# A change to a kernel

A Trainium2 kernel in Tile. Each change is traced through the code before it is run; then its result is given, and at the end why.

## The inputs

From the reference program:

~~~python
D_MODEL = 1024
BATCH = 1
SEQ = 512
DEPTH = 1
N_Q_HEADS = 16
N_KV_HEADS = 4
HEAD_DIM = 64
WINDOW = 128
ATTN_BLOCK = 128
ATTN_Q = N_Q_HEADS * HEAD_DIM
ATTN_KV = N_KV_HEADS * HEAD_DIM
SSM_EXPAND = 2
D_INNER = SSM_EXPAND * D_MODEL
SSM_HEAD_DIM = 64
N_SSM_HEADS = D_INNER // SSM_HEAD_DIM
N_SSM_GROUPS = 4
HEADS_PER_GROUP = N_SSM_HEADS // N_SSM_GROUPS
D_STATE = 128
CONV_WIDTH = 4
CHUNK = 128
CONV_DIM = D_INNER + 2 * N_SSM_GROUPS * D_STATE
OFF_Q = 0
OFF_K = OFF_Q + ATTN_Q
OFF_V = OFF_K + ATTN_KV
OFF_Z = OFF_V + ATTN_KV
OFF_XBC = OFF_Z + D_INNER
OFF_DT = OFF_XBC + CONV_DIM
OFF_GA = OFF_DT + N_SSM_HEADS
OFF_GS = OFF_GA + D_MODEL
D_IN_PROJ = OFF_GS + D_MODEL
D_FF = 2816
FFN_RES_WEIGHT = 0.5
LN_EPS = 1e-5
RMS_EPS = 1e-5
DEEPNORM_ALPHA = (2.0 * DEPTH) ** 0.25
DEEPNORM_BETA = (8.0 * DEPTH) ** -0.25
kernel_name = "hybrid_swa_sink_ssd_macaron_deepnorm"
_first_inputs = setup_inputs
_narrow_inputs = setup_inputs
~~~

The reference program's inputs, by name, type and shape:

~~~text
x: float32 [1, 512, 1024]
ffn1_w_gate: float32 [1, 1024, 2816]
ffn1_w_up: float32 [1, 1024, 2816]
ffn1_w_down: float32 [1, 2816, 1024]
ln1_g: float32 [1, 1024]
ln1_b: float32 [1, 1024]
w_in: float32 [1, 1024, 8736]
conv_w: float32 [1, 4, 3072]
conv_b: float32 [1, 3072]
dt_bias: float32 [1, 32]
a_log: float32 [1, 32]
d_skip: float32 [1, 32]
ssm_norm_w: float32 [1, 2048]
sinks: float32 [1, 16]
w_attn_branch: float32 [1, 1024, 1024]
w_ssm_branch: float32 [1, 2048, 1024]
w_out: float32 [1, 1024, 1024]
ln2_g: float32 [1, 1024]
ln2_b: float32 [1, 1024]
ffn2_w_gate: float32 [1, 1024, 2816]
ffn2_w_up: float32 [1, 1024, 2816]
ffn2_w_down: float32 [1, 2816, 1024]
ln3_g: float32 [1, 1024]
ln3_b: float32 [1, 1024]
~~~

## The kernel

This version passes the check below.

~~~python
import math
from contextlib import ExitStack
import concourse.bass as bass
import concourse.tile as tile
from concourse import mybir
from concourse._compat import with_exitstack
from concourse.masks import make_identity
F32 = mybir.dt.float32
F32R = mybir.dt.float32r
AF = mybir.ActivationFunctionType
ALU = mybir.AluOpType
P = 128
NT = 4
SEQ = 512
DM = 1024
DFF = 2816
NFF = DFF // P
NKV = 4
HD = 64
NG = 4
HPG = 8
NH = 32
OFF_K = 1024
OFF_V = 1280
OFF_Z = 1536
OFF_XBC = 3584
OFF_DT = 6656
OFF_GA = 6688
OFF_GS = 7712
ALPHA = 2.0 ** 0.25
LN_EPS = 1e-5
RMS_EPS = 1e-5
MASKED = -3.0e38
@with_exitstack
def hybrid_layer(
    ctx: ExitStack,
    tc: tile.TileContext,
    x, f1g, f1u, f1d, ln1g, ln1b, w_in, conv_w, conv_b, dt_bias, a_log, d_skip, norm_w, sinks,
    w_attn, w_ssm, w_out, ln2g, ln2b, f2g, f2u, f2d, ln3g, ln3b, out,
):
    nc = tc.nc
    x, out = x[0], out[0]
    f1g, f1u, f1d, f2g, f2u, f2d = (w[0] for w in (f1g, f1u, f1d, f2g, f2u, f2d))
    w_in, w_attn, w_ssm, w_out = (w[0] for w in (w_in, w_attn, w_ssm, w_out))
    keep = ctx.enter_context(tc.tile_pool(name="keep", bufs=1))
    wp = ctx.enter_context(tc.tile_pool(name="wp", bufs=4))
    psum = ctx.enter_context(tc.tile_pool(name="psum", bufs=4, space=bass.MemoryType.PSUM))
    dram = ctx.enter_context(tc.tile_pool(name="dram", bufs=1, space=bass.MemoryType.DRAM))
    def acc(name="acc"):
        return psum.tile([P, 512], F32, tag="acc", name=name)
    def sm(name="sm"):
        return psum.tile([P, 512], F32, tag="sm", name=name)
    def f(ap):
        return ap.bitcast(F32)
    heads = keep.tile([P, 3, NH], F32, name="heads")
    dtB, aB, dB = (heads[:, i] for i in range(3))
    ident = keep.tile([P, P], F32, name="ident")
    make_identity(nc, ident)
    ones = keep.tile([P, P], F32, name="ones")
    nc.vector.memset(ones, 1.0)
    upper = keep.tile([P, P], F32, name="upper")
    nc.gpsimd.affine_select(upper, ones, [[1, P]], ALU.is_ge, 0.0, base=0, channel_multiplier=-1)
    lower = keep.tile([P, P], F32, name="lower")
    nc.gpsimd.affine_select(lower, ones, [[-1, P]], ALU.is_gt, 0.0, base=0, channel_multiplier=1)
    lower_r = keep.tile([P, P], F32R, name="lower_r")
    nc.vector.tensor_copy(lower_r, lower)
    quarter = keep.tile([P, P], F32, name="quarter")
    nc.vector.tensor_scalar_mul(quarter, upper, 0.25)
    band = keep.tile([P, 2, P], F32, name="band")
    nc.vector.memset(band, 0.0)
    nc.gpsimd.affine_select(band[:, 0], band[:, 0], [[1, P]], ALU.is_gt, MASKED, base=0, channel_multiplier=-1)
    nc.gpsimd.affine_select(band[:, 1], band[:, 1], [[-1, P]], ALU.is_ge, MASKED, base=0, channel_multiplier=1)
    cols = keep.tile([P, 128], F32, name="cols")
    mhalf = cols[:, 120:124]
    nc.vector.memset(mhalf, -0.5)
    xT = keep.tile([P, 8, 2, SEQ], F32R, name="xT")
    x1d = dram.tile([SEQ, DM], F32, name="x1d")
    x2d = dram.tile([SEQ, DM], F32, name="x2d")
    m1d = dram.tile([8, P, SEQ], F32, name="m1d")
    gad = dram.tile([8, P, SEQ], F32, name="gad")
    gsd = dram.tile([8, P, SEQ], F32, name="gsd")
    def split_w(raw, n, shape, pool=None, own=0):
        h = (pool or wp).tile([P, 1024], F32R, tag="wh", name="wh", bufs=own or 4)
        l = (pool or wp).tile([P, 1024], F32R, tag="wl", name="wl", bufs=own or 4)
        nc.scalar.copy(h[:, :n], raw[:, :n])
        nc.vector.tensor_tensor(l[:, :n], raw[:, :n], f(h[:, :n]), ALU.subtract)
        a = shape[0]
        return (h[:, :n].rearrange("p (a b) -> p a b", a=a), l[:, :n].rearrange("p (a b) -> p a b", a=a))
    def fetch_w(*srcs):
        raw = wp.tile([P, 1024], F32, tag="raw", name="raw", bufs=3)
        a = srcs[0].shape[1]
        b = sum(s.shape[2] for s in srcs)
        rv = raw[:, :a * b].rearrange("p (a b) -> p a b", a=a)
        at = 0
        for s in srcs:
            nc.sync.dma_start(rv[:, :, at:at + s.shape[2]], s)
            at += s.shape[2]
        return raw, a * b, (a, b)
    def load_w(*srcs, pool=None, own=0):
        return split_w(*fetch_w(*srcs), pool=pool, own=own)
    def wcols(w, r0, nk, c0, n):
        return w[r0:r0 + nk * P, c0:c0 + n].rearrange("(k p) c -> p k c", p=P)
    cur = {}
    def mm3(ps, lh, ll, rh, rl, start, stop):
        nc.tensor.matmul(ps, lh, rh, start=start, stop=False)
        nc.tensor.matmul(ps, lh, rl, start=False, stop=False)
        cur["mm"] = nc.tensor.matmul(ps, ll, rh, start=False, stop=stop)
    def gemm_T(w, act, kk, col=0, ps=None, tok=slice(0, SEQ)):
        ps = ps or acc()
        wh, wl = w
        n = len(kk)
        for i, k in enumerate(kk):
            mm3(ps[:, tok], wh[:, i, col:col + P], wl[:, i, col:col + P], act[:, k, 0, tok], act[:, k, 1, tok], i == 0, i == n - 1)
        return ps
    def row_bcast(pool, vec, n, name):
        t = pool.tile([P, n], F32, name=name)
        nc.gpsimd.dma_start(t, vec.partition_broadcast(P))
        return t
    def split_act(dst, ps):
        a = nc.scalar.copy(dst[0], ps)
        b = nc.vector.tensor_tensor(dst[1], ps, f(dst[0]), ALU.subtract)
        return a.ins, b.ins
    def to_xT(t, b, r):
        ps = sm()
        for j in range(4):
            nc.tensor.transpose(ps[:, j * P:(j + 1) * P], r[:, j * P:(j + 1) * P], ident)
        d = xT[:, 4 * b:4 * b + 4]
        split_act((d[:, :, 0, t * P:(t + 1) * P], d[:, :, 1, t * P:(t + 1) * P]), ps.rearrange("p (j t) -> p j t", j=4))
    def norm_scale(sts, t, st, eps):
        mv = sts[:, 64 + 16 * t:80 + 16 * t]
        nc.vector.bn_aggr(mv[:, 0:2], st)
        nc.vector.tensor_scalar_add(mv[:, 2:3], mv[:, 1:2], eps)
        nc.gpsimd.tensor_tensor(mv[:, 3:4], mv[:, 2:3], mhalf[:, 0:1], ALU.pow)
        return mv[:, 0:1], mv[:, 3:4]
    def down(act, w, n_k, tail, own, scale, res, pool, gB, bB, eps, then):
        pss = [[None] * NT, [None] * NT]
        n2 = n_k // 2
        def mms(half, kk, w2, t):
            for j in range(2):
                k = 2 * kk + j
                tok = slice(t * P, (t + 1) * P)
                ps = pss[half][t]
                mm3(ps, act[:, k, 0, tok], act[:, k, 1, tok], w2[0][:, j], w2[1][:, j], k == 0, k == n_k - 1)
        tw = pool
        rs = []
        sts = pool.tile([P, P], F32, name="sts")
        for t in range(NT):
            r = pool.tile([P, DM], F32, name="r", bufs=4)
            nc.gpsimd.dma_start(r, res[t * P:(t + 1) * P, :])
            rs.append((r, sts[:, 16 * t:16 * t + 12].rearrange("p (a b) -> p a b", a=2)))
        def residual(half, t):
            r, st = rs[t]
            hs = slice(half * 512, half * 512 + 512)
            nc.vector.scalar_tensor_tensor(r[:, hs], pss[half][t], scale, r[:, hs], ALU.mult, ALU.add)
            nc.vector.bn_stats(st[:, half], r[:, hs])
        for half in range(2):
            pss[half] = [(sm if half == 0 else acc)(f"dn{half}{t}") for t in range(NT)]
            n_tail = tail if half == 1 else 0
            for kk in range(n2 - n_tail):
                w2 = load_w(wcols(w, kk * 256, 2, half * 512, 512))
                for t in range(NT):
                    mms(half, kk, w2, t)
            if half == 0:
                for t in range(NT):
                    residual(0, t)
        ws = [load_w(wcols(w, kk * 256, 2, 512, 512), pool=tw if i < own else None, own=own if i < own else 0)
              for i, kk in enumerate(range(n2 - tail, n2))]
        for t in range(NT):
            for i, w2 in enumerate(ws):
                mms(1, n2 - tail + i, w2, t)
            residual(1, t)
            r, st = rs[t]
            mu, rstd = norm_scale(sts, t, st, eps)
            for half in range(2):
                hs = slice(half * 512, half * 512 + 512)
                nc.vector.scalar_tensor_tensor(r[:, hs], r[:, hs], mu, gB[:, hs], ALU.subtract, ALU.mult)
                nc.vector.scalar_tensor_tensor(r[:, hs], r[:, hs], rstd, bB[:, hs], ALU.mult, ALU.add)
                then(t, half, r[:, hs])
    def ffn(wg, wu, wd, g, b, res, then, early=0, first=(), aside=None):
        with tc.tile_pool(name="ffn", bufs=1) as pool:
            gB = row_bcast(pool, g[0], DM, "gB")
            bB = row_bcast(pool, b[0], DM, "bB")
            hT = pool.tile([P, NFF, 2, SEQ], F32R, name="hT")
            pairs = {}
            def gate_up(i, toks):
                if i not in pairs:
                    ws = first if first and i == 0 else [load_w(wcols(w, 0, 8, i * P, P)) for w in (wg, wu)]
                    pairs[i] = [(w2, acc()) for w2 in ws]
                for w2, ps in pairs[i]:
                    gemm_T(w2, xT, range(8), ps=ps, tok=toks)
            for i in range(NFF):
                if early and i == 0:
                    for j in range(1):
                        gate_up(j, slice(0, early * P))
                gate_up(i, slice(early * P, SEQ) if early and i < 1 else slice(0, SEQ))
                pg, pu = (ps for _, ps in pairs.pop(i))
                t = pool.tile([P, SEQ], F32, tag="t", name="t", bufs=3)
                ins = nc.scalar.activation(t, pg, AF.Tanh, scale=0.5).ins
                if aside and i == 4:
                    aside(pool, ins)
                nc.vector.scalar_tensor_tensor(t, t, 1.0, pg, ALU.add, ALU.mult)
                nc.vector.tensor_tensor(t, t, pu, ALU.mult)
                split_act((hT[:, i, 0], hT[:, i, 1]), t)
            down(hT, wd, NFF, 4, 1, 0.25 / ALPHA, res, pool, gB, bB, LN_EPS / ALPHA ** 2, then)
    nc.scalar.activation(mhalf[:, 1:2], mhalf[:, 0:1], AF.Tanh)
    with tc.tile_pool(name="start", bufs=1) as pool:
        raw = fetch_w(wcols(f1g, 0, 8, 0, P))
        rs = []
        for k in range(8):
            rs.append(pool.tile([P, NT, P], F32, name="r0", bufs=8))
            nc.sync.dma_start(rs[k], x[:, k * P:(k + 1) * P].rearrange("(t p) c -> p t c", p=P))
        raw2 = fetch_w(wcols(f1u, 0, 8, 0, P))
        first = [split_w(*raw)]
        for k in range(8):
            ps = sm()
            for t in range(NT):
                nc.tensor.transpose(ps[:, t * P:(t + 1) * P], rs[k][:, t], ident)
            a, b = split_act((xT[:, k, 0], xT[:, k, 1]), ps)
        with tc.issue_after(a), tc.issue_after(b):
            first.append(split_w(*raw2))
    def small_operands(pool, ins):
        rows = pool.tile([P, 2, P], F32, tag="t", name="rows", bufs=3)
        nc.gpsimd.dma_start(rows[:96, 0], conv_w[0].rearrange("w (t p) -> (w t) p", p=P))
        nc.gpsimd.dma_start(rows[:24, 1], conv_b[0].rearrange("(t p) -> t p", p=P))
        for t, v in ((dtB, dt_bias), (aB, a_log), (dB, d_skip)):
            nc.gpsimd.dma_start(t, v[0].partition_broadcast(P))
        ps = sm()
        nc.tensor.transpose(ps[:, :96], rows[:96, 0], ident[:96, :96])
        nc.tensor.transpose(ps[:, 96:120], rows[:24, 1], ident[:24, :24])
        with tc.issue_after(ins):
            nc.scalar.copy(cols[:, :120], ps[:, :120])
            nc.scalar.activation(aB, aB, AF.Exp)
            nc.scalar.mul(aB, aB, -2.0)
            nc.scalar.mul(dB, dB, 0.5)
    def after(d):
        def then(t, half, r):
            nc.sync.dma_start(d[t * P:(t + 1) * P, half * 512:half * 512 + 512], r)
            to_xT(t, half, r)
        return then
    ffn(f1g, f1u, f1d, ln1g, ln1b, x, after(x1d), first=first, aside=small_operands)
    with tc.tile_pool(name="mix", bufs=1) as mix:
        dtv = mix.tile([P, NT, NH], F32, name="dtv")
        cst = {}
        def conv_tile(tl, pool):
            w = load_w(wcols(w_in, 0, 8, OFF_XBC + tl * P, P))
            ps = gemm_T(w, xT, range(8))
            if tl < 16:
                ct = mix.tile([P, SEQ], F32, name="ct", bufs=3)
            else:
                ct = pool.tile([P, SEQ], F32, name="BT" if tl < 20 else "CT")
            nc.scalar.activation(ct, ps, AF.Identity, bias=cols[:, 96 + tl:97 + tl], scale=cols[:, 72 + tl:73 + tl])
            for d in (1, 2, 3):
                i = (3 - d) * 24 + tl
                nc.vector.scalar_tensor_tensor(ct[:, d:], ps[:, :SEQ - d], cols[:, i:i + 1], ct[:, d:], ALU.mult, ALU.add)
            th = mix.tile([P, SEQ], F32, name="th", bufs=2)
            nc.scalar.activation(th, ct, AF.Tanh, scale=0.5)
            nc.vector.scalar_tensor_tensor(ct, th, 1.0, ct, ALU.add, ALU.mult)
            if tl < 16:
                g, i = tl // 4, tl % 4
                if i == 0:
                    cst["x", g] = pool.tile([P, NT, 512], F32, name="xn")
                dst = cst["x", g][:, :, i * P:(i + 1) * P]
            elif tl < 20:
                cst["B", tl - 16] = ct
                cst["Bn", tl - 16] = pool.tile([P, NT, P], F32, name="Bn")
                dst = cst["Bn", tl - 16]
            else:
                cst["C", tl - 20] = ct
                return
            def turn():
                ps = sm()
                for c in range(NT):
                    nc.tensor.transpose(ps[:, c * P:(c + 1) * P], ct[:, c * P:(c + 1) * P], ident)
                nc.scalar.copy(dst, ps.rearrange("p (c n) -> p c n", c=NT))
            return turn
        def z_tiles(g, pool):
            pss = []
            def part(k2):
                if k2 == 0:
                    pss.extend(acc("z") for _ in range(NT))
                w2 = load_w(wcols(w_in, k2 * 256, 2, OFF_Z + g * 512, 512))
                for t in range(NT):
                    tok = slice(t * P, (t + 1) * P)
                    for j in range(2):
                        k = 2 * k2 + j
                        mm3(pss[t], xT[:, k, 0, tok], xT[:, k, 1, tok], w2[0][:, j], w2[1][:, j], k == 0, k == 7)
                if k2 < 3:
                    return
                for t in range(NT):
                    zs = pool.tile([P, 512], F32, name="zs", bufs=4)
                    nc.scalar.activation(zs, pss[t], AF.Tanh, scale=0.5)
                    nc.vector.scalar_tensor_tensor(zs, zs, 1.0, pss[t], ALU.add, ALU.mult)
                    cst["z", g, t] = zs
            return [lambda k2=k2: part(k2) for k2 in range(4)]
        def xbc(g, pool):
            order = [4 * g + i for i in range(4)] + [16 + g, 20 + g]
            return [lambda tl=tl: conv_tile(tl, pool) for tl in order]
        def weave(mains, side=(), steps=0, first=0, free=0):
            side, done, late = iter(side), 0, []
            for i, m in enumerate(mains):
                nxt = m()
                with tc.issue_after(cur["mm"].ins):
                    if len(late) == 2:
                        fn = late.pop(0)
                        if fn:
                            fn()
                    late.append(nxt)
                    while done < steps * (i + 1 - first) // (len(mains) - first - free) and done < steps:
                        next(side, None)
                        done += 1
            for fn in late:
                if fn:
                    fn()
            for _ in side:
                pass
        with tc.tile_pool(name="attn", bufs=1) as ap:
            vs = ap.tile([P, NT, 2, 256], F32R, name="vs")
            kparts = [(0, 3), (3, 3), (6, 2)]
            wv = [load_w(wcols(w_in, k0 * P, n, OFF_V, 256), wcols(w_in, k0 * P, n, OFF_DT, NH)) for k0, n in kparts]
            for t in range(NT):
                ps = acc("vdt")
                tok = slice(t * P, (t + 1) * P)
                for (k0, n), w2 in zip(kparts, wv):
                    for j in range(n):
                        k = k0 + j
                        mm3(ps[:, :288], xT[:, k, 0, tok], xT[:, k, 1, tok], w2[0][:, j], w2[1][:, j], k == 0, k == 7)
                split_act((vs[:, t, 0], vs[:, t, 1]), ps[:, :256])
                nc.vector.tensor_tensor(dtv[:, t], ps[:, 256:288], dtB, ALU.add)
            dth = mix.tile([P, NT, NH], F32, name="dth")
            dA = mix.tile([P, NT, NH], F32, name="dA")
            dAr = mix.tile([P, 2, NT, NH], F32R, name="dAr")
            dec = mix.tile([P, 3, NT, NH], F32, name="dec")
            tmp = ap.tile([P, 4, NT, NH], F32, tag="ta", name="tmp", bufs=2)
            e, s, s2, q = (tmp[:, i] for i in range(4))
            nc.vector.scalar_tensor_tensor(e, dtv, -1.0, dtv, ALU.mult, ALU.max)
            nc.scalar.activation(e, e, AF.Exp, scale=-1.0)
            nc.vector.tensor_scalar_add(s, e, 2.0)
            nc.vector.reciprocal(s, s)
            nc.vector.tensor_tensor(s, s, e, ALU.mult)
            nc.vector.tensor_tensor(s2, s, s, ALU.mult)
            nc.vector.tensor_scalar_mul(q, s2, 1.0 / 17.0)
            for d in (15, 13, 11, 9, 7, 5, 3):
                nc.vector.scalar_tensor_tensor(q, q, 1.0 / d, s2, ALU.add, ALU.mult)
            nc.vector.scalar_tensor_tensor(q, q, 1.0, s, ALU.add, ALU.mult)
            nc.vector.tensor_scalar(dth, dtv, 0.0, 0.5, ALU.max, ALU.mult)
            nc.vector.tensor_tensor(dth, dth, q, ALU.add)
            nc.vector.tensor_tensor(dA, dth, aB.unsqueeze(1).broadcast_to([P, NT, NH]), ALU.mult)
            nc.vector.tensor_copy(dAr[:, 0], dA)
            nc.vector.tensor_tensor(dAr[:, 1], dA, f(dAr[:, 0]), ALU.subtract)
            ps = sm()
            dAf = dA.rearrange("p c h -> p (c h)")
            for i, m in enumerate((upper, lower, ones)):
                nc.tensor.matmul(ps[:, i * P:(i + 1) * P], m, dAf, start=True, stop=True)
            decf = dec.rearrange("p a c h -> p (a c h)")
            nc.scalar.activation(decf, ps[:, :384], AF.Exp)
            nc.vector.tensor_scalar_mul(decf[:, :256], decf[:, :256], 0.5)
            kT = ap.tile([P, NKV, 2, SEQ], F32R, name="kT")
            aT = ap.tile([P, 8, 2, SEQ], F32R, name="aT")
            qTs = {}
            def k_tile(i):
                ps = gemm_T(load_w(wcols(w_in, 0, 8, OFF_K + i * P, P)), xT, range(8))
                for j in range(2):
                    s_, o_ = slice(j * 64, j * 64 + 64), slice(64 - j * 64, 128 - j * 64)
                    g = 2 * i + j
                    nc.scalar.copy(kT[s_, g, 0], ps[s_])
                    nc.vector.tensor_tensor(kT[s_, g, 1], ps[s_], f(kT[s_, g, 0]), ALU.subtract)
                    nc.scalar.copy(kT[o_, g, 0], ps[s_])
                    nc.vector.tensor_copy(kT[o_, g, 1], f(kT[s_, g, 1]))
            def q_tile(i):
                g = i // 2
                if i % 2 == 0:
                    qTs[g] = ap.tile([P, 2, 2, SEQ], F32R, name="qT", bufs=2)
                ps = gemm_T(load_w(wcols(w_in, 0, 8, i * P, P)), xT, range(8))
                split_act((qTs[g][:, i % 2, 0], qTs[g][:, i % 2, 1]), ps)
            def attention():
                units = [(g, t) for g in range(NKV) for t in range(NT)]
                st = {}
                smls = ap.tile([P, 4, 8, 4], F32, name="smls")
                sinkB = smls[:, 3].rearrange("p a b -> p (a b)")[:, :16]
                nc.gpsimd.dma_start(sinkB, sinks[0].partition_broadcast(P))
                def scores(u):
                    g, t = u
                    tok = slice(t * P, (t + 1) * P)
                    nk = 1 if t == 0 else 2
                    ks = slice((t + 1 - nk) * P, (t + 1) * P)
                    pr = ap.tile([P, 4, 2 * P], F32, name="pr", bufs=2)
                    s3 = 4 * g + t
                    sml = smls[:, s3 % 3]
                    mx, nm, rs, es, rc = (sml[:, i] for i in range(5))
                    sink = sinkB[:, 4 * g:4 * g + 4]
                    bandv = band.rearrange("p a b -> p (a b)")[:, (2 - nk) * P:]
                    pss = [sm().rearrange("p (a b) -> p a b", a=2) for _ in range(2)]
                    for i in range(2):
                        for hh in range(2):
                            pp = slice(hh * 64, hh * 64 + 64)
                            q_, k_ = qTs[g][pp, i, :, tok], kT[pp, g, :, ks]
                            mm3(pss[hh][:, i, :nk * P], q_[:, 0], q_[:, 1], k_[:, 0], k_[:, 1], True, True)
                    for h in range(4):
                        nc.vector.tensor_tensor_reduce(
                            out=pr[:, h, :nk * P], in0=pss[h % 2][:, h // 2, :nk * P], in1=bandv, op0=ALU.add, op1=ALU.max,
                            scale=1.0, scalar=MASKED, accum_out=mx[:, h:h + 1])
                    nc.vector.scalar_tensor_tensor(nm, mx, 0.125, sink, ALU.mult, ALU.max)
                    nc.vector.tensor_tensor(es, sink, nm, ALU.subtract)
                    nc.vector.tensor_scalar_mul(nm, nm, -1.0)
                    for h in range(4):
                        nc.scalar.activation(pr[:, h, :nk * P], pr[:, h, :nk * P], AF.Exp, bias=nm[:, h:h + 1],
                                             scale=0.125, accum_out=rs[:, h:h + 1])
                    nc.scalar.activation(es, es, AF.Exp)
                    nc.vector.tensor_tensor(rc, rs, es, ALU.add)
                    nc.vector.reciprocal(rc, rc)
                    for h in range(4):
                        nc.vector.tensor_scalar_mul(pr[:, h, :nk * P], pr[:, h, :nk * P], rc[:, h:h + 1])
                    st[u] = (pr, nk)
                def turn(u):
                    pr, nk = st[u]
                    pts = []
                    for b in range(nk):
                        ps = sm()
                        for h in range(4):
                            nc.tensor.transpose(ps[:, h * P:(h + 1) * P], pr[:, h, b * P:(b + 1) * P], ident)
                        pt = ap.tile([P, 2, 4 * P], F32R, name="pt", bufs=3)
                        split_act((pt[:, 0], pt[:, 1]), ps)
                        pts.append(pt)
                    st[u] = pts
                def values(u):
                    g, t = u
                    pts = st.pop(u)
                    ps = sm()
                    nk = len(pts)
                    for b in range(nk):
                        v_ = vs[:, t + 1 - nk + b, :, g * HD:(g + 1) * HD]
                        mm3(ps[:HD], v_[:, 0], v_[:, 1], pts[b][:, 0], pts[b][:, 1], b == 0, b == nk - 1)
                    d = aT[:, 2 * g:2 * g + 2, :, t * P:(t + 1) * P]
                    pv = ps[:HD].rearrange("p (i j q) -> p i j q", i=2, j=2)
                    split_act((d[:HD, :, 0], d[:HD, :, 1]), pv[:, :, 0])
                    odd = ap.tile([HD, 2, P], F32R, name="odd", bufs=2)
                    split_act((odd, d[HD:, :, 1]), pv[:, :, 1])
                    nc.scalar.copy(d[HD:, :, 0], pv[:, :, 1])
                n = len(units)
                for s_ in range(n + 2):
                    if s_ < n:
                        scores(units[s_])
                    if 0 <= s_ - 2 < n:
                        values(units[s_ - 2])
                    if 0 <= s_ - 1 < n:
                        turn(units[s_ - 1])
                    yield
            def gate_tile(j):
                ps = gemm_T(load_w(wcols(w_in, 0, 8, OFF_GA + j * P, P)), xT, range(8))
                ta = ap.tile([P, SEQ], F32, tag="ta", name="ta", bufs=2)
                nc.scalar.activation(ta, ps, AF.Tanh, scale=0.5)
                nc.gpsimd.dma_start(gad[j], ta)
            def y_attn_tile(j):
                ps = gemm_T(load_w(wcols(w_attn, 0, 8, j * P, P)), aT, range(8))
                ta = ap.tile([P, SEQ], F32, tag="ta", name="ta", bufs=2)
                nc.gpsimd.dma_start(ta, gad[j])
                nc.vector.scalar_tensor_tensor(ta, ta, 1.0, ps, ALU.add, ALU.mult)
                nc.gpsimd.dma_start(m1d[j], ta)
            k_tile(0)
            q_tile(0)
            q_tile(1)
            k_tile(1)
            side = attention()
            mains = [lambda i=i: q_tile(i) for i in range(2, 8)] + xbc(0, mix)
            mains += [lambda j=j: gate_tile(j) for j in range(8)]
            weave(mains, side, 18, 0, 2)
            for j in range(8):
                y_attn_tile(j)
        with tc.tile_pool(name="ssd", bufs=1) as sp:
            ysum = sp.tile([P, 8, SEQ], F32, name="ysum")
            def ssd(g):
                uT = sp.tile([P, 4, 2, SEQ], F32R, name="uT", bufs=1)
                cst["u", g] = uT
                xn, BT, CT, Bn = cst["x", g], cst["B", g], cst["C", g], cst["Bn", g]
                hs = slice(g * HPG, (g + 1) * HPG)
                normB = sp.tile([P, 512], F32, name="normB", bufs=1)
                nc.gpsimd.dma_start(normB, norm_w[0, g * 512:(g + 1) * 512].partition_broadcast(P))
                def hb(ap):
                    return ap.unsqueeze(2).broadcast_to([P, HPG, HD])
                def hv(ap):
                    return ap.rearrange("p (h d) -> p h d", h=HPG)
                st = [{} for _ in range(NT)]
                def lead(c):
                    st[c]["ud"] = []
                    for q4 in range(2):
                        ud = sp.tile([P, 2, 4, P], F32R, name="ud", bufs=2)
                        h0 = g * HPG + 4 * q4
                        for i in range(2):
                            nc.gpsimd.tensor_tensor(
                                ud[:, i], upper.unsqueeze(1).broadcast_to([P, 4, P]),
                                f(dAr[:, i, c, h0:h0 + 4]).unsqueeze(2).broadcast_to([P, 4, P]), ALU.mult)
                        st[c]["ud"].append(ud)
                def decays(c):
                    tok = slice(c * P, (c + 1) * P)
                    segs = []
                    for ud in st[c]["ud"]:
                        ps = sm()
                        udv = ud.rearrange("p i h l -> p i (h l)")
                        nc.tensor.matmul(ps, lower_r, udv[:, 0], start=True, stop=False)
                        nc.tensor.matmul(ps, lower_r, udv[:, 1], start=False, stop=True)
                        seg = sp.tile([P, 4, P], F32, name="seg", bufs=4)
                        nc.scalar.activation(seg.rearrange("p h l -> p (h l)"), ps, AF.Exp)
                        segs.append(seg)
                    pcb = sm()
                    nc.tensor.matmul(pcb[:, :P], BT[:, tok], CT[:, tok], start=True, stop=True)
                    cb = sp.tile([P, P], F32, name="cb", bufs=2)
                    nc.vector.tensor_tensor(cb, pcb[:, :P], quarter, ALU.mult)
                    for seg in segs:
                        nc.vector.tensor_tensor(seg, seg, cb.unsqueeze(1).broadcast_to([P, 4, P]), ALU.mult)
                    xdt = sp.tile([P, 512], F32, name="xdt", bufs=2)
                    nc.vector.tensor_tensor(hv(xdt), hv(xn[:, c]), hb(dth[:, c, hs]), ALU.mult)
                    yx = sp.tile([P, 512], F32, name="yx", bufs=2)
                    nc.gpsimd.tensor_tensor(hv(yx), hv(xn[:, c]), hb(dB[:, hs]), ALU.mult)
                    xds = None
                    if c + 1 < NT:
                        xds = sp.tile([P, 512], F32, name="xds", bufs=1)
                        nc.gpsimd.tensor_tensor(hv(xds), hv(xdt), hb(dec[:, 1, c, hs]), ALU.mult)
                    st[c].update(segs=segs, xdt=xdt, yx=yx, xds=xds)
                def products(c):
                    tok = slice(c * P, (c + 1) * P)
                    segs, xdt, yx, xds = (st[c][k] for k in ("segs", "xdt", "yx", "xds"))
                    py = sm()
                    for h in range(HPG):
                        nc.tensor.matmul(py[:, h * HD:(h + 1) * HD], segs[h // 4][:, h % 4], xdt[:, h * HD:(h + 1) * HD],
                                         start=True, stop=True)
                    nc.vector.tensor_tensor(yx, yx, py, ALU.add)
                    if c > 0:
                        prev = st[c]["prev"]
                        po = sm()
                        nc.tensor.matmul(po, CT[:, tok], prev, start=True, stop=True)
                        yo = sp.tile([P, 512], F32, name="yo", bufs=1)
                        nc.vector.tensor_tensor(hv(yo), hv(po), hb(dec[:, 0, c, hs]), ALU.mult)
                        nc.vector.tensor_tensor(yx, yx, yo, ALU.add)
                    if c + 1 < NT:
                        pst = sm()
                        nc.tensor.matmul(pst, Bn[:, c], xds, start=True, stop=True)
                        new = sp.tile([P, 512], F32, name="prev", bufs=2)
                        if c == 0:
                            nc.vector.tensor_copy(new, pst)
                        else:
                            nc.gpsimd.tensor_tensor(hv(new), hv(prev), hb(dec[:, 2, c, hs]), ALU.mult)
                            nc.vector.tensor_tensor(new, new, pst, ALU.add)
                        st[c + 1]["prev"] = new
                    nc.vector.tensor_tensor(yx, yx, cst.pop(("z", g, c)), ALU.mult)
                    rs = sp.tile([P, P], F32, name="rs", bufs=2)
                    sq = sp.tile([P, 512], F32, name="yo", bufs=1)
                    nc.scalar.activation(sq, yx, AF.Square, accum_out=rs[:, 0:1])
                    nc.vector.tensor_scalar(rs[:, 0:1], rs[:, 0:1], 1.0 / 512.0, 4.0 * RMS_EPS, ALU.mult, ALU.add)
                    nc.gpsimd.tensor_tensor(rs[:, 1:2], rs[:, 0:1], mhalf[:, 0:1], ALU.pow)
                    nc.vector.scalar_tensor_tensor(yx, yx, rs[:, 1:2], normB, ALU.mult, ALU.mult)
                def turn(c):
                    tok = slice(c * P, (c + 1) * P)
                    yx = st[c]["yx"]
                    ps = sm()
                    for i in range(4):
                        nc.tensor.transpose(ps[:, i * P:(i + 1) * P], yx[:, i * P:(i + 1) * P], ident)
                    split_act((uT[:, :, 0, tok], uT[:, :, 1, tok]), ps.rearrange("p (i t) -> p i t", i=4))
                lead(0)
                yield
                for c in range(NT + 1):
                    if c < NT:
                        decays(c)
                        yield
                    if c > 0:
                        turn(c - 1)
                    if c < NT:
                        products(c)
                        if c + 1 < NT:
                            lead(c + 1)
                        yield
            def w_ssm_tiles(g, done):
                def two(j2):
                    w = load_w(wcols(w_ssm, g * 512, 4, j2 * 256, 256))
                    for c in range(2):
                        j = 2 * j2 + c
                        done(j, gemm_T(w, cst["u", g], range(4), c * P))
                return [lambda j2=j2: two(j2) for j2 in range(4)]
            def first(j, ps):
                nc.scalar.copy(ysum[:, j], ps)
            def add(j, ps):
                nc.vector.tensor_tensor(ysum[:, j], ysum[:, j], ps, ALU.add)
            def gs_tile(j):
                ps = gemm_T(load_w(wcols(w_in, 0, 8, OFF_GS + j * P, P)), xT, range(8))
                tg = sp.tile([P, SEQ], F32, name="tg", bufs=1)
                nc.scalar.activation(tg, ps, AF.Tanh, scale=0.5)
                nc.gpsimd.dma_start(gsd[j], tg)
                m1 = sp.tile([P, SEQ], F32, name="m1", bufs=1)
                nc.gpsimd.dma_start(m1, m1d[j])
                nc.vector.scalar_tensor_tensor(ysum[:, j], tg, 1.0, ysum[:, j], ALU.add, ALU.mult)
                nc.vector.tensor_tensor(ysum[:, j], ysum[:, j], m1, ALU.add)
            def last(j, ps):
                t = sp.tile([P, SEQ], F32, name="zs", bufs=4)
                nc.gpsimd.dma_start(t, gsd[j])
                nc.vector.scalar_tensor_tensor(t, t, 1.0, ps, ALU.add, ALU.mult)
                nc.vector.tensor_tensor(t, t, ysum[:, j], ALU.add)
                split_act((xT[:, j, 0], xT[:, j, 1]), t)
            weave(z_tiles(0, sp) + xbc(1, sp) + z_tiles(1, sp), ssd(0), 10, 2, 4)
            weave(w_ssm_tiles(0, first) + xbc(2, mix) + z_tiles(2, sp), ssd(1), 10, 0, 2)
            weave(w_ssm_tiles(1, add) + xbc(3, sp) + z_tiles(3, sp), ssd(2), 10, 0, 2)
            weave(w_ssm_tiles(2, add) + [lambda j=j: gs_tile(j) for j in range(8)], ssd(3), 10, 0, 2)
            for m in w_ssm_tiles(3, last):
                m()
        with tc.tile_pool(name="proj", bufs=1) as pool:
            gB = row_bcast(pool, ln2g[0], DM, "gB2")
            bB = row_bcast(pool, ln2b[0], DM, "bB2")
            down(xT, w_out, 8, 4, 3, 0.5 / ALPHA, x1d, pool, gB, bB, LN_EPS / ALPHA ** 2, after(x2d))
    ffn(f2g, f2u, f2d, ln3g, ln3b, x2d,
        lambda t, half, r: nc.sync.dma_start(out[t * P:(t + 1) * P, half * 512:half * 512 + 512], r), NT - 1)
_INS = ["x", "ffn1_w_gate", "ffn1_w_up", "ffn1_w_down", "ln1_g", "ln1_b", "w_in", "conv_w", "conv_b", "dt_bias", "a_log",
        "d_skip", "ssm_norm_w", "sinks", "w_attn_branch", "w_ssm_branch", "w_out", "ln2_g", "ln2_b", "ffn2_w_gate",
        "ffn2_w_up", "ffn2_w_down", "ln3_g", "ln3_b"]
_OUTS = [((1, 512, 1024), "float32")]
def kernel(**inputs):
    import numpy as _np
    import concourse.bacc as _bacc
    import concourse.tile as _tile
    from concourse import mybir as _mybir
    from concourse.bass_utils import run_bass_kernel_spmd as _run
    nc = _bacc.Bacc("TRN2", target_bir_lowering=False, num_devices=1)
    arrays, args = {}, []
    for name in _INS:
        a = _np.ascontiguousarray(inputs[name])
        arrays[f"in_{name}_dram"] = a
        args.append(nc.dram_tensor(f"in_{name}_dram", a.shape, _mybir.dt.from_np(a.dtype), kind="ExternalInput").ap())
    for i, (shape, dtype) in enumerate(_OUTS):
        dt = _mybir.dt.from_np(_np.dtype(dtype))
        args.append(nc.dram_tensor(f"out_{i}_dram", shape, dt, kind="ExternalOutput").ap())
    with _tile.TileContext(nc) as tc:
        hybrid_layer(tc, *args)
    r = _run(nc, [arrays], core_ids=[0])
    return r.results[0]["out_0_dram"]
~~~

## The check

Each version is built for the chip and then run in the instruction-level simulator with its race detector on. The run must end, and the outputs must be finite and agree with the reference within bounds. A version can fail by a data race, a semaphore race, a deadlock, NaN or inf, wrong values, a read of memory that it has not written, or a refusal by the build. The simulator fills memory that was never written with NaN and refuses most reads of bytes that still belong to an earlier tile. Tile gives a tile its slot at its first write; tiles of one tag take their slots in the order in which the code first writes them, while other ready work may be reordered; a deadlock over slots is found when the kernel is built. The race detector takes semaphore waits and drains, with what follows from them, as order. Queue order serves between TensorE's matmuls and transposes, except in the row-tile case below; on another engine it does not order a compute instruction's write after an earlier compute instruction's read, whatever the distance. It also counts as data races, when nothing orders them, two engines on one PSUM bank and 32-partition quadrant, reads included; two matmuls from different row tiles of one tiling mode into one bank and quadrant; and two Pool instructions in which different Q7 cores both read or both write the same 16 partitions, the cores being counted from each operand's start partition. A wait on an engine's compute instruction covers its earlier compute instructions. Most reads of SBUF or PSUM bytes last written under another tensor's name are refused, padding included.

## Change 1, to the kernel above

~~~diff
--- before.py
+++ after.py
@@ -52,8 +52,8 @@
         return psum.tile([P, 512], F32, tag="sm", name=name)
     def f(ap):
         return ap.bitcast(F32)
-    heads = keep.tile([P, 3, NH], F32, name="heads")
-    dtB, aB, dB = (heads[:, i] for i in range(3))
+    heads = keep.tile([P, 4, NH], F32, name="heads")
+    dtB, aB, dB, nwc = (heads[:, i] for i in range(4))
     ident = keep.tile([P, P], F32, name="ident")
     make_identity(nc, ident)
     ones = keep.tile([P, P], F32, name="ones")
@@ -222,13 +222,16 @@
         rows = pool.tile([P, 2, P], F32, tag="t", name="rows", bufs=3)
         nc.gpsimd.dma_start(rows[:96, 0], conv_w[0].rearrange("w (t p) -> (w t) p", p=P))
         nc.gpsimd.dma_start(rows[:24, 1], conv_b[0].rearrange("(t p) -> t p", p=P))
+        nc.gpsimd.dma_start(rows[32:48, 1], norm_w[0].rearrange("(t p) -> t p", p=P))
         for t, v in ((dtB, dt_bias), (aB, a_log), (dB, d_skip)):
             nc.gpsimd.dma_start(t, v[0].partition_broadcast(P))
         ps = sm()
         nc.tensor.transpose(ps[:, :96], rows[:96, 0], ident[:96, :96])
         nc.tensor.transpose(ps[:, 96:120], rows[:24, 1], ident[:24, :24])
+        nc.tensor.transpose(ps[:, 128:144], rows[32:48, 1], ident[32:48, 32:48])
         with tc.issue_after(ins):
             nc.scalar.copy(cols[:, :120], ps[:, :120])
+            nc.scalar.copy(nwc[:, :16], ps[:, 128:144])
             nc.scalar.activation(aB, aB, AF.Exp)
             nc.scalar.mul(aB, aB, -2.0)
             nc.scalar.mul(dB, dB, 0.5)
@@ -353,7 +356,8 @@
                 nc.tensor.matmul(ps[:, i * P:(i + 1) * P], m, dAf, start=True, stop=True)
             decf = dec.rearrange("p a c h -> p (a c h)")
             nc.scalar.activation(decf, ps[:, :384], AF.Exp)
-            nc.vector.tensor_scalar_mul(decf[:, :256], decf[:, :256], 0.5)
+            nc.vector.tensor_scalar_mul(dec[:, 0], dec[:, 0], 0.5)
+            nc.vector.scalar_tensor_tensor(dec[:, 1], dec[:, 1], 0.5, dth, ALU.mult, ALU.mult)
             kT = ap.tile([P, NKV, 2, SEQ], F32R, name="kT")
             aT = ap.tile([P, 8, 2, SEQ], F32R, name="aT")
             qTs = {}
@@ -473,8 +477,6 @@
                 cst["u", g] = uT
                 xn, BT, CT, Bn = cst["x", g], cst["B", g], cst["C", g], cst["Bn", g]
                 hs = slice(g * HPG, (g + 1) * HPG)
-                normB = sp.tile([P, 512], F32, name="normB", bufs=1)
-                nc.gpsimd.dma_start(normB, norm_w[0, g * 512:(g + 1) * 512].partition_broadcast(P))
                 def hb(ap):
                     return ap.unsqueeze(2).broadcast_to([P, HPG, HD])
                 def hv(ap):
@@ -505,23 +507,22 @@
                     nc.tensor.matmul(pcb[:, :P], BT[:, tok], CT[:, tok], start=True, stop=True)
                     cb = sp.tile([P, P], F32, name="cb", bufs=2)
                     nc.vector.tensor_tensor(cb, pcb[:, :P], quarter, ALU.mult)
-                    for seg in segs:
-                        nc.vector.tensor_tensor(seg, seg, cb.unsqueeze(1).broadcast_to([P, 4, P]), ALU.mult)
-                    xdt = sp.tile([P, 512], F32, name="xdt", bufs=2)
-                    nc.vector.tensor_tensor(hv(xdt), hv(xn[:, c]), hb(dth[:, c, hs]), ALU.mult)
+                    for h in range(HPG):
+                        s_, h_ = segs[h // 4][:, h % 4], g * HPG + h
+                        nc.vector.scalar_tensor_tensor(s_, s_, dth[:, c, h_:h_ + 1], cb, ALU.mult, ALU.mult)
                     yx = sp.tile([P, 512], F32, name="yx", bufs=2)
                     nc.gpsimd.tensor_tensor(hv(yx), hv(xn[:, c]), hb(dB[:, hs]), ALU.mult)
                     xds = None
                     if c + 1 < NT:
                         xds = sp.tile([P, 512], F32, name="xds", bufs=1)
-                        nc.gpsimd.tensor_tensor(hv(xds), hv(xdt), hb(dec[:, 1, c, hs]), ALU.mult)
-                    st[c].update(segs=segs, xdt=xdt, yx=yx, xds=xds)
+                        nc.gpsimd.tensor_tensor(hv(xds), hv(xn[:, c]), hb(dec[:, 1, c, hs]), ALU.mult)
+                    st[c].update(segs=segs, yx=yx, xds=xds)
                 def products(c):
                     tok = slice(c * P, (c + 1) * P)
-                    segs, xdt, yx, xds = (st[c][k] for k in ("segs", "xdt", "yx", "xds"))
+                    segs, yx, xds = (st[c][k] for k in ("segs", "yx", "xds"))
                     py = sm()
                     for h in range(HPG):
-                        nc.tensor.matmul(py[:, h * HD:(h + 1) * HD], segs[h // 4][:, h % 4], xdt[:, h * HD:(h + 1) * HD],
+                        nc.tensor.matmul(py[:, h * HD:(h + 1) * HD], segs[h // 4][:, h % 4], xn[:, c, h * HD:(h + 1) * HD],
                                          start=True, stop=True)
                     nc.vector.tensor_tensor(yx, yx, py, ALU.add)
                     if c > 0:
@@ -547,14 +548,17 @@
                     nc.scalar.activation(sq, yx, AF.Square, accum_out=rs[:, 0:1])
                     nc.vector.tensor_scalar(rs[:, 0:1], rs[:, 0:1], 1.0 / 512.0, 4.0 * RMS_EPS, ALU.mult, ALU.add)
                     nc.gpsimd.tensor_tensor(rs[:, 1:2], rs[:, 0:1], mhalf[:, 0:1], ALU.pow)
-                    nc.vector.scalar_tensor_tensor(yx, yx, rs[:, 1:2], normB, ALU.mult, ALU.mult)
+                    nc.scalar.activation(yx, yx, AF.Copy, scale=rs[:, 1:2])
                 def turn(c):
                     tok = slice(c * P, (c + 1) * P)
                     yx = st[c]["yx"]
                     ps = sm()
                     for i in range(4):
                         nc.tensor.transpose(ps[:, i * P:(i + 1) * P], yx[:, i * P:(i + 1) * P], ident)
-                    split_act((uT[:, :, 0, tok], uT[:, :, 1, tok]), ps.rearrange("p (i t) -> p i t", i=4))
+                    for i in range(4):
+                        w_, p_ = nwc[:, 4 * g + i:4 * g + i + 1], ps[:, i * P:(i + 1) * P]
+                        nc.scalar.activation(uT[:, i, 0, tok], p_, AF.Copy, scale=w_)
+                        nc.vector.scalar_tensor_tensor(uT[:, i, 1, tok], p_, w_, f(uT[:, i, 0, tok]), ALU.mult, ALU.subtract)
                 lead(0)
                 yield
                 for c in range(NT + 1):
~~~

### Trace

**Step 1. The hunks.**
- H1: `heads` grows to [P, 4, 32]; new view `nwc = heads[:, 3]`; 128 more bytes per partition in `keep`.
- H2: new GpSimd DMA into `rows[32:48, 1]` (tag "t"); a third transpose into `ps[:, 128:144]` (tag "sm"); a ScalarE copy into `nwc[:, :16]`.
- H3: the halving of `decf[:, :256]` is split; `dec[:, 1]` also takes `dth`.
- H4: `normB` and its DMA leave `sp`.
- H5: `xdt` leaves; `dth` is folded into `seg` per head; `xds` reads `xn`.
- H6: the `py` matmuls read `xn`.
- H7: `yx` is scaled by `rs[:, 1:2]` on ScalarE.
- H8: `turn` applies `nwc` columns during the split into `uT`.

**Step 2. H2, data.** `norm_w[0]` has 2048 elements, so `"(t p) -> t p"` gives [16, 128], matching `rows[32:48, 1]`. Are these bytes shared with another DMA? The others write `rows[:96, 0]` and `rows[:24, 1]`, which are disjoint. `ident[32:48, 32:48]` is a 16×16 identity starting at partition 32, like the data. The output is [128, 16], and `nwc[p, t] = norm_w[128t + p]`. The copy reads only columns 128 to 143, which the transpose writes; columns 120 to 127 stay unread.

**Step 3. H2, the array tiles.** The Trainium skill, page "TensorE: Matmul & The Clock Gate", states that a transpose is a matmul and that the row of the tile position follows the start partition of the SBUF operands. The three writes into the one `ps = sm()`, a [P, 512] fp32 tile of 2 KiB per partition, which is one bank:
- T1: `rows[:96, 0]`, 96 rows from partition 0, spanning three row groups; columns 0 to 95.
- T2: `rows[:24, 1]`, 24 rows from partition 0, fitting one 32-row group, row position 0; columns 96 to 119.
- T3 (new): `rows[32:48, 1]`, 16 rows from partition 32, fitting one 32-row group, row position 32; columns 128 to 143.

All three outputs cover partitions 0 to 127, so all four quadrants of that bank. T2 and T3 have the same tile shape (at most 32 rows, 128 output partitions) and different row positions. Before the change both transposes started at row 0.

**Step 4. What orders T2 before T3?** The two lines are adjacent on the TensorE queue:
`nc.tensor.transpose(ps[:, 96:120], rows[:24, 1], ident[:24, :24])`
`nc.tensor.transpose(ps[:, 128:144], rows[32:48, 1], ident[32:48, 32:48])`
Tile gives these two TensorE instructions queue order only, and the check does not accept queue order across row tiles of one tiling mode in one bank and quadrant. Could a wait of T3 on another engine carry the order? T3 waits for its own DMA into `rows[32:48, 1]` and for `ident`; neither depends on T2. The first reader of `ps`, `nc.scalar.copy(cols[:, :120], ps[:, :120])`, is traced after T3, so T3 has no dependency on it. Disjoint columns do not help: the Trainium skill, page "PSUM — Partial Sum Buffer", states that different row tiles cannot use one bank at the same time, that software must synchronise them, and that such writes raised the collision error or gave wrong sums. The passing attention code shows the contrast: `pp = slice(hh * 64, hh * 64 + 64)` writes `pss[hh]`, a separate `sm()` tile per row tile. Here T2 and T3 share a tile. This is a bank conflict with nothing between the two writes, at `i == 4` of the first `ffn`.

**Step 5. H3, arithmetic.** `decf` is "(a c h)" with 4 × 32 = 128 columns per `a`, so `[:, :256]` was `dec[:, 0]` and `dec[:, 1]`. The new lines give `dec0 × 0.5` and `dec1 × 0.5 × dth`. `dth` is [P, 4, 32], the same shape as `dec[:, 1]`, and is finished by `tensor_tensor(dth, dth, q, ALU.add)` earlier on VectorE. Old `xds = xn × dth × dec1 × 0.5`; new `xds = xn × (dec1 × 0.5 × dth)`. Equal up to rounding.

**Step 6. H5 and H6.** `py = segᵀ @ rhs` contracts over the partition, the source token. Old term: `seg[s, l] × cb[s, l] × (xn[s] × dth[s, h])`. New: `(seg[s, l] × dth[s, h]) × cb[s, l] × xn[s]`, with `dth[:, c, h_:h_ + 1]` as a [P, 1] scalar on partition s. Indices: g = 0, h = 0 gives `h_` = 0; g = 1, h = 5 gives `segs[1][:, 1]`, `h_` = 13, matching `h0 = 8 + 4`, plus 1; g = 3, h = 7 gives 31, in range. All operands are SBUF fp32 starting at partition 0.

**Step 7. Longer life of `xn`.** `xn` is now last read in `products(3)` rather than `decays(3)`. Can a slot cycle form? Tag "xn" has one slot per pool: groups 0 and 2 in `mix`, 1 and 3 in `sp`. `ssd(0)` ends in the first weave, and `xbc(2, mix)` writes in the second. `ssd(1)` ends in the second weave; `xbc(3, sp)` writes in the third. Each release precedes the next first write in trace order, so no cycle.

**Step 8. H4, H7, space and waits.** Removing `normB` drops a 2 KiB slot and the wait of the last `yx` operation on its DMA; `xdt` frees 4 KiB. Growth is 128 bytes in `keep`; no sum is made here, so that it fits is only likely. The new ScalarE operation reads `rs[:, 1:2]`, written by GpSimd in the line before, and follows the `Square` read of `yx` on the same engine; both are plain tile dependencies for Tile's semaphores. A per-partition pointer scale is a legal ACTIVATE operand. Whether the builder accepts it with `AF.Copy` is not in the printed lines, and the Trainium skill does not say.

**Step 9. H8.** After the transpose, partition p of block i is channel 512g + 128i + p, and `nwc[p, 4g + i]` is that weight; the last index, 4 × 3 + 3 = 15, lies inside the written `[:, :16]`. High part: `p_ × w_` stored as float32r; low part: `p_ × w_` minus it. One PSUM tensor input per instruction. ScalarE and VectorE alternate on one bank: the VectorE read for i follows the ScalarE write of `uT[:, i, 0, tok]`, and the ScalarE read for i + 1 shares a tensor and bank with it, a pair of two engines that Tile serialises. Closed.

**Step 10. Weighing.** Values, indices and slots hold, and space likely does. The one fault traced is step 4: two 32-row-tile transposes at rows 0 and 32 into one bank and all quadrants, with queue order only, which holds on every schedule. It falls in the first feed-forward block, ahead of all SSD changes. A build refusal over `AF.Copy` with a pointer scale would come earlier but rests on nothing printed. The forecast is a data race, a PSUM bank conflict in `small_operands`.

Verdict before the run: it fails with a data race (chance of passing: 13 in 100).

### Result

The version failed with a data race.

~~~text
PsumBankConflict: PSUM bank conflict (core 0): PE WRITE(sm_526) and the earlier PE WRITE(sm_526) both use PSUM bank 0, partitions 0-31, and nothing orders them: the earlier instruction is PE instruction #274 and engine PE is only synchronized with PE instructions through #176. PSUM collision: two Tensor Engine matmuls from different row tiles (stationary operands at SBUF partitions 0 and 32, tiling mode 32x128) write the same PSUM bank quadrant (partitions 0-127 and 0-127) without ordering. The PE array runs different row tiles of one tiling mode concurrently; on trn2 this is NRT error 1004 (PSUM_COLLISION) at 4 or more fp32 columns per matmul and silently wrong sums at 1-2 columns.
Prior Instruction I-528 :  PE Matmult wait:S[DMASW2_49]>=32 out=[dt.float32@sm_526_set+96:[[512, 128], [1, 24]]] in=[dt.float32@ident_67_set:[[128, 24], [1, 24]], dt.float32@rows_519_set+128:[[256, 24], [1, 128]]] start_tensor_calc=True stop_tensor_calc=True is_transpose=True tile_size=(32, 128) tile_position=(0, 0)  update:S[PE_49]++1
Current Instruction I-529 :  PE Matmult wait:S[DMASW3_49]>=32 out=[dt.float32@sm_526_set+128:[[512, 128], [1, 16]]] in=[dt.float32@ident_67_set+4128:[[128, 16], [1, 16]], dt.float32@rows_519_set+8320:[[256, 16], [1, 128]]] start_tensor_calc=True stop_tensor_calc=True is_transpose=True tile_size=(32, 128) tile_position=(32, 0)  update:S[PE_49]++1
~~~

## Trying a fix

Step 4 found it: I-528 reads `rows[:24, 1]` at position (0, 0), I-529 `rows[32:48, 1]` at (32, 0); both write `sm_526`, bank 0, unordered. The repair must supply one row position; a third plane of `rows` gives it without a second PSUM tile.

~~~diff
--- before.py
+++ after.py
@@ -220,8 +220,8 @@
             first.append(split_w(*raw2))
     def small_operands(pool, ins):
-        rows = pool.tile([P, 2, P], F32, tag="t", name="rows", bufs=3)
+        rows = pool.tile([P, 3, P], F32, tag="t", name="rows", bufs=3)
         nc.gpsimd.dma_start(rows[:96, 0], conv_w[0].rearrange("w (t p) -> (w t) p", p=P))
         nc.gpsimd.dma_start(rows[:24, 1], conv_b[0].rearrange("(t p) -> t p", p=P))
-        nc.gpsimd.dma_start(rows[32:48, 1], norm_w[0].rearrange("(t p) -> t p", p=P))
+        nc.gpsimd.dma_start(rows[:16, 2], norm_w[0].rearrange("(t p) -> t p", p=P))
         for t, v in ((dtB, dt_bias), (aB, a_log), (dB, d_skip)):
             nc.gpsimd.dma_start(t, v[0].partition_broadcast(P))
@@ -229,5 +229,5 @@
         nc.tensor.transpose(ps[:, :96], rows[:96, 0], ident[:96, :96])
         nc.tensor.transpose(ps[:, 96:120], rows[:24, 1], ident[:24, :24])
-        nc.tensor.transpose(ps[:, 128:144], rows[32:48, 1], ident[32:48, 32:48])
+        nc.tensor.transpose(ps[:, 128:144], rows[:16, 2], ident[:16, :16])
         with tc.issue_after(ins):
             nc.scalar.copy(cols[:, :120], ps[:, :120])
~~~

Both 32-row transposes now sit at row position 0, where TensorE queue order serves. `rows` grows to 1536 bytes per partition, still under the 2048 bytes of the other tag "t" tiles, so space is unchanged. The third transpose reads only written rows and its output columns stay the same. The remaining risk is a later fault in the SSD hunks, such as the `AF.Copy` scale or a wrong value, that the early stop hid; the traced arithmetic makes that unlikely. Chance of passing: 88 in 100.

The patched version passed the check.

The run confirms that the build and the check accept the third plane and the shared row position; it was not run on a chip. The patch cures the fault: the second row tile is gone, no part of the change is given up, and the printed code shows no other place to mend. "The repair must supply one row position" is too strong: a second PSUM tile, in another bank, would also do.

## Why change 1 failed

The rule, from the message and from the Trainium skill, page "PSUM — Partial Sum Buffer": different row tiles of one tiling mode must not write one bank and quadrant at once, and software has to order them. Before the change, the 24-row transpose and its neighbour on `rows[:96, 0]` both started at partition 0, so no second row position existed.

A chip would be harmed whenever the two writes overlap, which nothing prevents: both sources give error 1004 from 4 fp32 columns per matmul, and these writes have 24 and 16 (on a chip: not run).

The trace in hindsight. Step 4 decided it, on the tile positions of step 3. The 32-row tile size in step 3 was inferred from the row counts, and the message prints it. The open doubt of step 8, `AF.Copy` with a pointer scale, is settled: the build accepted it, since the first failure came in the run. The patched version keeps the lines of steps 5 to 9 and passes, which supports them together, in the simulator only.

To carry over. When a change adds or moves a matmul or transpose, list the other TensorE writes into the same PSUM tile and compare tile size, row position and the quadrants written. The operand of either write may be the one that starts at a partition other than 0. Same size with a different row, on a shared quadrant, needs a cure such as another bank, a common row position, or a wait or an explicit drain between the two, even with disjoint columns.
